# A change to a kernel

A Trainium2 kernel in Tile for eight cores. Each change is traced through the code before it is run; then its result is given, and at the end why.

## The inputs

From the reference program:

~~~python
D_MODEL = 1024
BATCH = 1
SEQ = 256
DEPTH = 1
GRID_W = 64
CTX_LEN = 256
HEAD_DIM = 64
KV_HEADS = 2
A_HEADS = 8
B_HEADS = 8
GROUP = A_HEADS // KV_HEADS
Q_BLOCK = 128
WINDOW = 128
BAND = Q_BLOCK + 2 * WINDOW
ROPE_HALF = HEAD_DIM // 2
ROPE_THETA = 10000.0
N_EXPERTS = 32
TOP_K = 4
D_EXPERT = D_MODEL
SWIGLU_ALPHA = 1.702
SWIGLU_LIMIT = 7.0
RMS_EPS = 1e-6
ATTN_SCALE = HEAD_DIM ** -0.5
NEG_INF = -1e30
KV_W = KV_HEADS * HEAD_DIM
Q_A = A_HEADS * HEAD_DIM
Q_B = B_HEADS * HEAD_DIM
KV_COLS = 4 * KV_W
IN_COLS = KV_COLS + Q_A + Q_B + 2 * D_MODEL
kernel_name = 'hybrid_gated_gqa_window_moe_dit_block'
_drawn_inputs = setup_float32
def setup_float32(seed: int = 0) -> dict:
    key = jax.random.key(0)
    ks = jax.random.split(key, 22)
    L, D = DEPTH, D_MODEL
    def nrm(k, shape, scale):
        return jax.random.normal(k, shape, jnp.float32) * scale
    return {
        'x': nrm(ks[0], (BATCH, SEQ, D), 1.0),
        'c': nrm(ks[1], (BATCH, D), 1.0),
        'ctx': nrm(ks[2], (BATCH, CTX_LEN, D), 1.0),
        'c_ctx': nrm(ks[3], (D,), 1.0),
        'w_mod': nrm(ks[4], (L, D, 6 * D), 0.5 * D ** -0.5),
        'b_mod': nrm(ks[5], (L, 6 * D), 0.01),
        'norm1_g': 1.0 + nrm(ks[6], (L, D), 0.02),
        'norm2_g': 1.0 + nrm(ks[7], (L, D), 0.02),
        'w_in': nrm(ks[8], (L, D, IN_COLS), D ** -0.5),
        'q_norm_g': 1.0 + nrm(ks[9], (L, HEAD_DIM), 0.02),
        'k_norm_g': 1.0 + nrm(ks[10], (L, HEAD_DIM), 0.02),
        'sink': nrm(ks[11], (L, B_HEADS), 0.5),
        'w_br_a': nrm(ks[12], (L, Q_A, D), Q_A ** -0.5),
        'w_br_b': nrm(ks[13], (L, Q_B, D), Q_B ** -0.5),
        'w_o': nrm(ks[14], (L, D, D), D ** -0.5),
        'w_router': nrm(ks[15], (L, D, N_EXPERTS), D ** -0.5),
        'b_router': nrm(ks[16], (L, N_EXPERTS), 0.01),
        'w_e1': nrm(ks[17], (L, N_EXPERTS, D, 2 * D_EXPERT), D ** -0.5),
        'b_e1': nrm(ks[18], (L, N_EXPERTS, 2 * D_EXPERT), 0.01),
        'w_e2': nrm(ks[19], (L, N_EXPERTS, D_EXPERT, D), D_EXPERT ** -0.5),
        'b_e2': nrm(ks[20], (L, N_EXPERTS, D), 0.01),
        'final_g': 1.0 + nrm(ks[21], (D,), 0.02),
    }
def setup_float32(seed=0):
    import zlib
    import numpy as np
    out = dict(_drawn_inputs(seed))
    spreads = {}
    factors = {'ctx': 2.775,
     'b_mod': 3.109,
     'norm1_g': 8.0,
     'norm2_g': 3.688,
     'q_norm_g': 8.0,
     'k_norm_g': 8.0,
     'sink': 8.0,
     'b_router': 4.85,
     'b_e1': 23.485,
     'b_e2': 64.0,
     'final_g': 7.346}
    for name, (base, spread) in spreads.items():
        noise = np.random.default_rng([zlib.crc32(name.encode()), seed]).standard_normal(out[name].shape)
        drawn = base * np.exp(spread * noise) if base else spread * noise
        out[name] = __import__('jax').numpy.asarray(drawn.astype(out[name].dtype))
    for name, factor in factors.items():
        out[name] = (out[name] * factor).astype(out[name].dtype)
    return out
def setup_inputs():
    return {k: jnp.asarray(v).astype(jnp.bfloat16) for k, v in setup_float32(0).items()}
~~~

## The kernel

This version passes the check below. Parts that the changes do not touch are left out, as marked.

~~~python
import numpy as np
import concourse.bass as bass
import concourse.tile as tile
from concourse import mybir
BF = mybir.dt.bfloat16
F32 = mybir.dt.float32
HF = mybir.dt.float16
AF = mybir.ActivationFunctionType
ALU = mybir.AluOpType
AX = mybir.AxisListType
CAPS = (18, 28, 37, 42)
AHEAD = 900
C = 64
NPBF = mybir.dt.np(BF) if hasattr(mybir.dt, "np") else None
def input_shard_spec():
    s = ("core_a", "core_b", "hbm")
    return {
        "w_mod": (None, None, s),
        "b_mod": (None, s),
        "sink": (None, s),
        "w_br_a": (None, None, s),
        "w_br_b": (None, None, s),
        "w_o": (None, s, None),
        "w_e1": (None, s, None, None),
        "b_e1": (None, s, None),
        "w_e2": (None, s, None, None),
    }
def _bf16(a):
    import ml_dtypes
    return np.ascontiguousarray(np.asarray(a, np.float32).astype(ml_dtypes.bfloat16))
def _constants():
    i = np.arange(128)
    ident = np.eye(128)
    upper = (i[:, None] < i[None, :]).astype(np.float32)
    blk = (i[:, None] // 4 == i[None, :] // 4).astype(np.float32)
    m0 = np.where(i[None, :] > i[:, None], -1e30, 0.0)
    m1 = np.where(i[None, :] < i[:, None], -1e30, 0.0)
    iota1 = np.tile(np.arange(1, C + 1), (128, 1))
    sel = np.zeros((128, 128))
    for q in range(4):
        sel[q, q::4] = 1.0
    cb = np.concatenate([upper, m0, m1, iota1, sel, blk], axis=1)
    inv = 10000.0 ** (-(np.arange(16, dtype=np.float64) * 2.0 / 32))
    tok = np.arange(256)
    ang = np.concatenate([(tok // 64)[:, None] * inv, (tok % 64)[:, None] * inv], axis=1)
    cos, sin = np.cos(ang), np.sin(ang)
    ct = np.zeros((256, 64))
    st = np.zeros((256, 64))
    for h in range(2):
        ct[:, 32 * h : 32 * h + 16] = ct[:, 32 * h + 16 : 32 * h + 32] = cos[:, 16 * h : 16 * h + 16]
        st[:, 32 * h : 32 * h + 16] = -sin[:, 16 * h : 16 * h + 16]
        st[:, 32 * h + 16 : 32 * h + 32] = sin[:, 16 * h : 16 * h + 16]
    cr = np.concatenate([ct[:128], ct[128:], st[:128], st[128:]], axis=1)
    return _bf16(ident), _bf16(cb), np.ascontiguousarray(cr.astype(np.float32))
def kernel(tc, ins, outs):
    nc = tc.nc
    G = [list(range(8))]
    V, S, T, P, SY = nc.vector, nc.scalar, nc.tensor, nc.gpsimd, nc.sync
    ET = mybir.EngineType
# ... lines 60 to 63 left out
    pid = SY.partition_id()
# ... lines 65 to 68 left out
    ):
        n_ps = [0]
        def ps(shape=(128, 512), dt=F32):
            n_ps[0] += 1
            return pp.tile(list(shape), dt, name=f"ps{n_ps[0]}", tag="ps")
        def t_(shape, dt, name, tag=None, bufs=1):
            return cp.tile(list(shape), dt, name=name, tag=tag or name, bufs=bufs)
        W1B, W2B = 11, 12
        def big(shape, name, dt=BF):
            return wp.tile(list(shape), dt, name=name, tag="w1", bufs=W1B)
        def mid(shape, name, dt=BF):
            return wp.tile(list(shape), dt, name=name, tag="w2", bufs=W2B)
        mhalf = t_([128, 4], F32, "mhalf")
        V.memset(mhalf[:], -0.5)
        def rsq(out, in_, eps):
            P.tensor_scalar(out, in_, eps, None, op0=ALU.add)
            P.tensor_tensor(out, out, mhalf[:, 0 : out.shape[-1]], op=ALU.pow)
        modC = t_([128, 8, 12], F32, "modC")
        yAll = t_([128, 8, 256], HF, "yAll")
        oRcv = t_([128, 8, 256], HF, "oRcv")
        h2All = t_([128, 2, 1024], BF, "h2All")
        cwRcv = t_([128, 2, 4], F32, "cwRcv")
        mRcv, fRcv = yAll, h2All[:].rearrange("p t (r n) -> p (t r) n", r=4)
        rc = [modC, yAll, oRcv, h2All, cwRcv]
        with tc.collective(replica_groups=G, shared_outs=[r[:] for r in rc], sems=7) as cc, \
             nc.allow_non_contiguous_dma("small column loads"), \
             tc.manual_schedule(engines={ET.PE, ET.Activation, ET.DVE, ET.Pool, ET.SP}):
            s_mod, s_y, s_o, s_h2, s_cw, s_m, s_f = cc.sems
            flight = []
            def ld(out, in_, kb=0):
                i_ = SY.dma_start(out=out, in_=in_)
                ahead = 0
                for j_, b in reversed(flight):
                    if ahead >= AHEAD:
                        tc.add_manual_dep(i_.ins, j_.ins.name, mybir.DependencyInfo(mybir.DependencyClass.Sync, mybir.DependencyReason.DATA), reason="bounded queue")
                        break
                    ahead += b
                if kb:
                    flight.append((i_, kb))
                return i_
            crow = t_([16, 128], BF, "crow")
            ld(crow[0:8], ins["c"][0, :].rearrange("(t p) -> t p", p=128))
# ... lines 111 to 131 left out
            n1r = t_([8, 128], BF, "n1r")
            ld(n1r[:], ins["norm1_g"][0].rearrange("(t p) -> t p", p=128))
            cr = t_(list(cr_np.shape), F32, "cr")
            ld(cr[:], cr_d[:, :], 128)
            ropeC = cr[:, 0:128].rearrange("p (t d) -> p t d", t=2)
            ropeS = cr[:, 128:256].rearrange("p (t d) -> p t d", t=2)
            gqk = t_([128, 2, 64], BF, "gqk")
            ld(gqk[:, 0], ins["q_norm_g"][:, :].to_broadcast([128, 64]))
            ld(gqk[:, 1], ins["k_norm_g"][:, :].to_broadcast([128, 64]))
            win = big([128, 8, 384], "win")
            wing = mid([128, 8, 256], "wing")
            xn = big([128, 4, 1024], "xn", HF)
            hT = big([128, 8, 512], "hT", HF)
            oP = mid([128, 2, 1024], "oP", HF)
            w_in = ins["w_in"][0].rearrange("(t p) n -> p t n", p=128)
            kvh = pid // 4
            cols = [
                (128, 64, kvh * 64), (192, 64, 256 + kvh * 64),
                (0, 64, 512 + pid * 64), (64, 64, 1024 + pid * 64),
                (256, 64, 128 + kvh * 64), (320, 64, 384 + kvh * 64),
            ]
            for o, n, src in cols:
                ld(win[:, :, o : o + n], w_in[:, :, bass.ds(src, n)], 240)
            blk_ = t_([128, 128], F32, "blk")
            idf_ = t_([128, 128], F32, "idf")
            ones_ = t_([128, 128], BF, "ones")
            blk, idf, ones = blk_[:], idf_[:], ones_[:]
            ld(cb[:], cb_d[:, :], 180)
            for g in range(2):
                ld(wing[:, :, 128 * g : 128 * g + 128], w_in[:, :, bass.ds(1536 + 1024 * g + pid * 128, 128)], 480)
                if g == 0:
                    snk = t_([128, 1], BF, "snk")
                    ld(snk[:], ins["sink"][:, :].to_broadcast([128, 1]))
            wbr = t_([128, 8, 128], BF, "wbr")
            ld(wbr[0:64], ins["w_br_a"][0].rearrange("(j p) n -> p j n", p=64), 240)
            ngb = t_([4, 2, 256], BF, "ngb")
            ld(ngb[:, 0], ins["norm2_g"][0].rearrange("(q n) -> q n", q=4))
            ld(wbr[64:128], ins["w_br_b"][0].rearrange("(j p) n -> p j n", p=64), 240)
            ld(ngb[:, 1], ins["final_g"][:].rearrange("(q n) -> q n", q=4))
            wo = t_([128, 1024], BF, "wo")
            ld(wo[:], ins["w_o"][0], 256)
            xloc = t_([128, 256], BF, "xloc")
            ld(xloc[:], ins["x"][0][bass.ds(pid * 32, 32), :].rearrange("a (q n) -> (a q) n", q=4))
            wrb = t_([128, 8, 32], BF, "wrb")
            ld(wrb[:], ins["w_router"][0].rearrange("(b p) e -> p b e", p=128), 150)
            w1t, w2t = {}, {}
            todo = []
            late = []
            for pr in range(2):
                for c in range(4):
                    todo += [(k, 2 * pr + n, c, h) for k in (1, 2) for n in range(2) for h in range(4 if k == 1 else 2)]
            fed = [0]
            gates = []
            def feed(upto=10**6):
                while todo and fed[0] < upto:
                    kd, e, c, h = todo[0]
                    if h == 0:
                        if free[kd] == 0:
                            return
                        free[kd] -= 1
                        (w1t if kd == 1 else w2t)[e, c] = big([128, 8, 512], f"w1_{e}_{c}") if kd == 1 else mid([128, 2, 1024], f"w2_{e}_{c}")
                    todo.pop(0)
                    if kd == 1:
                        i_ = ld(w1t[e, c][:, 2 * h : 2 * h + 2], ins["w_e1"][0, e].rearrange("(t p) n -> p t n", p=128)[:, 2 * h : 2 * h + 2, c * 512 : c * 512 + 512], 256)
                    else:
                        i_ = ld(w2t[e, c][:, h], ins["w_e2"][0, e, c * 256 + 128 * h : c * 256 + 128 * h + 128], 256)
                    for g in gates:
                        tc.add_manual_dep(i_.ins, g.ins.name, mybir.DependencyInfo(mybir.DependencyClass.Sync, mybir.DependencyReason.DATA), reason="behind the exchange")
                    gates.clear()
                    fed[0] += 1
                    if late:
                        late.pop(0)()
            def release(kd, n):
                free[kd] += n
                feed(cap[0])
            cap = [0]
            def gate(inst, upto):
                gates.append(inst)
                cap[0] = upto
                feed(upto)
# ... lines 212 to 221 left out
            def warm(n):
                wps = ps()
                for _ in range(n):
                    T.matmul(wps[:], lhsT=ident, rhs=wsrc[0], start=True, stop=True)
# ... lines 226 to 242 left out
            def stats(j):
                S.activation(junk[:], xs[:, j], AF.Square, accum_out=ss[:, j : j + 1])
                V.scalar_tensor_tensor(junk2[:], xs[:, j + 1], 1.0, xs[:, j + 1], op0=ALU.mult, op1=ALU.mult, accum_out=ss[:, j + 1 : j + 2])
                rsq(rs[:, j : j + 2], ss[:, j : j + 2], 1024e-6)
            def normed(j):
                for i in (j, j + 1):
                    V.tensor_scalar(xn[:, i], xs[:, i], rs[:, i : i + 1], 32.0, op0=ALU.mult, op1=ALU.mult)
# ... lines 250 to 260 left out
            i_ = cc.remote_dma_broadcast_einops(modC[:], modL[:], remote_sem=s_mod, repeat="R p f -> S p R f")
            cc.wait_inc(s_mod, i_, acquire=[modC[:]])
            release(1, 1)
            release(2, 1)
# ... lines 265 to 270 left out
            def rope_tables():
                P.tensor_copy(gall[:], gqk[:])
                for b in range(2):
                    P.tensor_copy(rv[:, :, b, :], gv[:, :, 1 - b, :])
                for i in range(2):
                    for tab, src, g in ((Ct, ropeC, gall), (St, ropeS, grot)):
                        P.tensor_tensor(tab[:, i, :, 0], g[:], src[:, i].unsqueeze(1).to_broadcast([128, 2, 64]), op=ALU.mult)
                        S.copy(tab[:, i, :, 1], src[:, i].unsqueeze(1).to_broadcast([128, 2, 64]))
# ... lines 279 to 321 left out
            def proj(i):
                pj = ps([128, 256])
                lo = 0 if i < 2 else 128
                for k in (0, 4, 1, 5, 2, 6, 3, 7):
                    T.matmul(pj[:, lo:256], lhsT=hT[:, k, i * 128 : i * 128 + 128], rhs=win[:, k, lo:256], start=(k == 0), stop=(k == 7))
                for n, h in enumerate((0, 2) if i < 2 else (2,)):
                    S.activation(jk[:], pj[:, h * 64 : h * 64 + 64], AF.Square, accum_out=ssh[:, i, n : n + 1])
                nh = 2 if i < 2 else 1
                rsq(rsh[:, i, 0:nh], ssh[:, i, 0:nh], 64e-6)
                return pj
# ... lines 332 to 347 left out
            def ctxk(i, pj):
                yb = ybs[i]
                t1 = t_([128, 64], F32, f"ck{i}", "ck", 2)
                V.tensor_scalar(t1[:], pj[:, 128:192], rsh[:, i, 0:1], 8.0, op0=ALU.mult, op1=ALU.mult)
                V.tensor_tensor(yb[:, 128:192], t1[:], gall[:, 1], op=ALU.mult)
                S.copy(yb[:, 192:256], pj[:, 192:256])
                T.transpose(ptt[:, 256 + i * 128 : 256 + i * 128 + 128], yb[:, 128:256], identh[:])
# ... lines 355 to 386 left out
            def sm_max(i, b):
                mx = t_([128, 1], F32, f"mx{i}{b}")
                nm = nms[i, b] = t_([128, 1], F32, f"nm{i}{b}")
                V.reduce_max(mx[:], pss[i, b][:], axis=AX.X)
                if b == 1:
                    V.scalar_tensor_tensor(mx[:], mx[:], 0.125, sk[:], op0=ALU.mult, op1=ALU.max)
                V.tensor_scalar(nm[:], mx[:], -0.125 if b == 0 else -1.0, None, op0=ALU.mult)
            def sm_exp(i, b):
                pe = pes[i, b] = t_([128, 512], HF, f"pe{i}{b}", "pe", 4)
                sm = sms[i, b] = t_([128, 1], F32, f"sm{i}{b}")
                S.activation(pe[:], pss[i, b][:], AF.Exp, scale=0.125, bias=nms[i, b][:], accum_out=sm[:])
                if b == 1:
                    es = t_([128, 1], F32, f"es{i}")
                    S.activation(es[:], sk[:], AF.Exp, bias=nms[i, b][:])
                    sms[i, 2] = es
            py, pz = ps([128, 256]), ps([128, 256])
            def sm_t(i, b, eng):
                ppt = ps([128, 512], HF)
                for j in range(4):
                    T.transpose(ppt[:, j * 128 : j * 128 + 128], pes[i, b][:, j * 128 : j * 128 + 128], identh[:])
                pT = pTs[i, b] = t_([128, 512], HF, f"pT{i}{b}", "pT", 3)
                eng(pT[:], ppt[:])
            ris = {}
            def sm_ri(i, b):
                sm = sms[i, b]
                if b == 1:
                    V.tensor_tensor(sm[:], sm[:], sms[i, 2][:], op=ALU.add)
                ri = ris[i, b] = t_([128, 1], F32, f"ri{i}{b}")
                V.reciprocal(ri[:], sm[:])
            def sm_z(i, b):
                T.matmul(pz[64 * b : 64 * b + 64, i * 128 : i * 128 + 128], lhsT=ris[i, b][:].to_broadcast([128, 64]), rhs=idf, start=True, stop=True)
            def sm_pv(i, b):
                sl = slice(64 * b, 64 * b + 64)
                for j in range(4):
                    T.matmul(py[sl, i * 128 : i * 128 + 128], lhsT=vv[:, j, sl], rhs=pTs[i, b][:, j * 128 : j * 128 + 128], start=(j == 0), stop=(j == 3))
            rows = t_([128, 6, 256], F32, "rows")
            bcs = []
            for v in range(4):
                if v % 2 == 0:
                    bc2 = t_([128, 2, 2, 128], F32, f"bc{v}", "gbb", 2)
                bc = bc2[:, v % 2]
                bcs.append(bc)
                for b in range(2):
                    P.tensor_copy(bc[:, b].rearrange("p (t q) -> p t q", q=4), mcv[:, 0, 8 * (v + 2) + b : 8 * (v + 2) + b + 7 : 2].unsqueeze(1).to_broadcast([128, 32, 4]))
            def row_mm(v):
                pr_ = ps([128, 2, 128])
                for b in range(2):
                    T.matmul(pr_[:, b], lhsT=bcs[v][:, b], rhs=idf, start=True, stop=True)
                return pr_
            sm_max(0, 0)
            sm_exp(0, 0)
# ... lines 438 to 462 left out
            i_ = cc.remote_dma_broadcast_einops(yAll[:], yT[:], remote_sem=s_y, repeat="R p f -> S p R f")
            cc.wait_inc(s_y, i_, acquire=[yAll[:]])
            gate(g_, CAPS[1])
            for v in range(4):
# ... lines 467 to 479 left out
            for g in range(2):
                V.tensor_copy(be1c[:, :, :, :, g, :].rearrange("p a c n j -> p a n c j"), pb1[:, g, :].rearrange("p (a n c j) -> p a n c j", a=2, n=2, c=4))
            wr = t_([128, 8, 32], F32, "wr")
            V.tensor_copy(wr[:], wrb[:])
            warm(10)
            pa, pbb = ps([128, 256]), ps([128, 256])
            for j in range(8):
                T.matmul(pa[:], lhsT=wbr[0:64, j], rhs=yAll[0:64, j], start=(j == 0), stop=(j == 7))
                T.matmul(pbb[:], lhsT=wbr[64:128, j], rhs=yAll[64:128, j], start=(j == 0), stop=(j == 7))
            ma = t_([128, 256], F32, "ma", "rt1", 2)
            mb = t_([128, 256], F32, "mb", "rt1", 2)
            mg = t_([128, 256], HF, "mg")
            V.scalar_tensor_tensor(ma[:], tg[:, 0], 1.0, pa[:], op0=ALU.add, op1=ALU.mult)
            V.scalar_tensor_tensor(mb[:], tg[:, 1], 1.0, pbb[:], op0=ALU.add, op1=ALU.mult)
            V.tensor_tensor(mg[:], ma[:], mb[:], op=ALU.add)
            mgv = mg[:].rearrange("p (i t) -> p t i", t=2)
            for i in range(2):
                for h in range(2):
                    po = ps()
                    T.matmul(po[:], lhsT=mgv[:, i, :], rhs=wo[:, h * 512 : h * 512 + 512], start=True, stop=True)
                    g_ = (V.tensor_copy if h == 0 else S.copy)(oP[:, i, h * 512 : h * 512 + 512], po[:])
            i_ = cc.remote_dma_broadcast_einops(
                oRcv[:], oP[:].rearrange("p t (q n) -> p (t q) n", q=4), remote_sem=s_o,
                rearrange="R (S p) j n -> S (p j) R n")
            cc.wait_inc(s_o, i_, acquire=[oRcv[:]])
            gate(g_, CAPS[2])
            release(2, 1)
            warm(16)
            pos = ps([128, 256])
            for r in range(8):
                T.matmul(pos[:], lhsT=identh[:], rhs=oRcv[:, r], start=(r == 0), stop=(r == 7))
            x1 = t_([128, 256], F32, "x1")
            V.scalar_tensor_tensor(x1[:], pos[:], 0.5, g1r, op0=ALU.mult, op1=ALU.mult)
            V.tensor_tensor(x1[:], x1[:], xloc[:], op=ALU.add)
            jq = t_([128, 256], F32, "jq", "rt2", 2)
            def row_rstd(x, name):
                s1 = t_([128, 1], F32, name + "s")
                V.scalar_tensor_tensor(jq[:], x[:], 1.0, x[:], op0=ALU.mult, op1=ALU.mult, accum_out=s1[:])
                pt_ = ps([128, 1])
                T.matmul(pt_[:], lhsT=blk, rhs=s1[:], start=True, stop=True)
                r1 = t_([128, 1], F32, name + "r")
                V.tensor_scalar(r1[:], pt_[:], 1.0 / 1024, 1e-6, op0=ALU.mult, op1=ALU.add)
                r2 = t_([128, 1], F32, name + "r2")
                P.tensor_tensor(r2[:], r1[:], mhalf[:, 0:1], op=ALU.pow)
                return r2
            r2 = row_rstd(x1, "n2")
            h2 = t_([128, 256], F32, "h2", "pT", 3)
            h2b = t_([128, 256], BF, "h2b")
            V.scalar_tensor_tensor(h2[:], x1[:], r2[:], A2[:], op0=ALU.mult, op1=ALU.mult)
            V.tensor_tensor(h2[:], h2[:], sh2r, op=ALU.add)
            g_ = S.copy(h2b[:], h2[:])
            i_ = cc.remote_dma_broadcast_einops(
                h2All[:].rearrange("p t (q n) -> p (t q) n", q=4), h2b[:], remote_sem=s_h2,
                repeat="R (p j) n -> S (R p) j n", sizes={"p": 16, "j": 8})
            cc.wait_inc(s_h2, i_, acquire=[h2All[:]])
            gate(g_, CAPS[3])
            ph = ps([128, 2, 128])
            for b in range(2):
                T.transpose(ph[:, b, :], h2[:, b * 128 : b * 128 + 128], idf)
            h2T = t_([128, 2, 128], F32, "h2T", "pT", 3)
            V.tensor_copy(h2T[:], ph[:])
            pl = ps([32, 32])
            hv = h2T[:].rearrange("p b (i q) -> p b q i", q=4)
            for q in range(4):
                for b in range(2):
                    T.matmul(pl[:], lhsT=hv[:, b, q, :], rhs=wr[:, q * 2 + b, :], start=(q + b == 0), stop=(q * 2 + b == 7))
            lg = t_([32, 32], F32, "lg")
            V.tensor_tensor(lg[:], pl[:], brb[:], op=ALU.add)
            m8 = t_([32, 8], F32, "m8")
            V.max(m8[:], lg[:])
            nm8 = t_([32, 1], F32, "nm8")
            V.tensor_scalar(nm8[:], m8[:, 0:1], -1.0, None, op0=ALU.mult)
            el = t_([32, 32], F32, "el")
            S.activation(el[:], lg[:], AF.Exp, bias=nm8[:])
# ... lines 554 to 557 left out
            V.reciprocal(rw[:], sw[:])
            cwn = t_([32, 32], F32, "cwn")
            g_ = V.tensor_scalar(cwn[:], cw[:], rw[:], None, op0=ALU.mult)
            i_ = cc.remote_dma_broadcast_einops(
                cwRcv[:], cwn[:], remote_sem=s_cw, rearrange="R (p t) (S e) -> S (R p) t e", sizes={"t": 2, "e": 4})
            cc.wait_inc(s_cw, i_, acquire=[cwRcv[:]])
            gate(g_, 10**6)
            warm(8)
            mk = t_([128, 8], BF, "mk")
            cwv = cwRcv[:].rearrange("p t e -> p (t e)")
            V.tensor_scalar(mk[:], cwv, 0.0, None, op0=ALU.is_gt)
            pp_ = ps([128, 8])
            T.matmul(pp_[:], lhsT=upper, rhs=mk[:], start=True, stop=False)
            T.matmul(pp_[:, 4:8], lhsT=ones, rhs=mk[:, 0:4], start=False, stop=True)
            pm_ = t_([128, 8], F32, "pm_")
            V.scalar_tensor_tensor(pm_[:], pp_[:], 1.0, mk[:], op0=ALU.add, op1=ALU.mult)
            cwh = t_([128, 8], F32, "cwh")
            V.tensor_scalar(cwh[:], cwv, 0.5, None, op0=ALU.mult)
            sel = t_([128, 2, 4, C], BF, "sel", "pe", 4)
            selw = t_([128, 2, 4, C], BF, "selw", "pe", 4)
            def mk_sel(pr):
                for i in range(2):
                    for e in (2 * pr, 2 * pr + 1):
                        a = i * 4 + e
                        V.tensor_scalar(sel[:, i, e], iota1, pm_[:, a : a + 1], None, op0=ALU.is_equal)
            xgs = []
            for pr in range(2):
                xg = t_([128, 8, 2 * C], BF, f"xg{pr}", ("Ct", "St")[pr])
                xgs.append(xg)
                mk_sel(pr)
                for k2 in range(2):
                    pgx = ps([128, 4, 2 * C])
                    for kk in range(4):
                        k = k2 * 4 + kk
                        for i in range(2):
                            T.matmul(pgx[:, kk], lhsT=h2All[:, i, k * 128 : k * 128 + 128], rhs=sel[:, i, 2 * pr : 2 * pr + 2].rearrange("p e s -> p (e s)"), start=(i == 0), stop=(i == 1))
                    (V.tensor_copy if k2 % 2 == 0 else S.copy)(xg[:, k2 * 4 : k2 * 4 + 4], pgx[:])
            for i in range(2):
                for e in range(4):
                    a = i * 4 + e
                    P.tensor_scalar(selw[:, i, e], sel[:, i, e], cwh[:, a : a + 1], None, op0=ALU.mult)
            selT = t_([128, 2, 2, 128], BF, "selT", "pe", 4)
            pst = ps([128, 2, 2, 128], BF)
            for pr in range(2):
                for i in range(2):
                    T.transpose(pst[:, pr, i], selw[:, i, 2 * pr : 2 * pr + 2].rearrange("p e s -> p (e s)"), ident)
            S.copy(selT[:], pst[:])
            pct = ps([32, 32])
            T.transpose(pct[:], cwn[:], idf[0:32, 0:32])
            c4 = t_([32, 4, 32, 4], BF, "c4", "pe", 4)
            V.memset(c4[:], 0.0)
            for q in range(4):
                V.tensor_copy(c4[:, q, :, q], pct[:])
            pbi = ps([128, 256])
            for q in range(4):
                T.matmul(pbi[:], lhsT=c4[:, q].rearrange("e i q -> e (i q)"), rhs=be2[:, q * 256 : q * 256 + 256], start=(q == 0), stop=(q == 3))
            x1b = t_([128, 256], F32, "x1b")
            V.tensor_tensor(x1b[:], pbi[:], g2r, op=ALU.mult)
            V.tensor_tensor(x1b[:], x1b[:], x1[:], op=ALU.add)
            pout = [ps() for _ in range(4)]
            acts, py2 = {}, {}
            def gemm1(pr, c):
                pu = ps([128, 2, 2, 2, C])
                for n in range(2):
                    e = 2 * pr + n
                    w1v = w1t[e, c][:].rearrange("p k (j g) -> p k g j", g=2)
                    for g in range(2):
                        for j in range(2):
                            for k in range(8):
                                T.matmul(pu[:, n, g, j], lhsT=w1v[:, k, g, j * 128 : j * 128 + 128], rhs=xgs[pr][:, k, n * C : n * C + C], start=(k == 0), stop=(k == 7))
                    release(1, 1)
                gb = t_([128, 2, 2, 2, C], F32, f"gb{pr}{c}", "gbb", 2)
                V.tensor_tensor(gb[:].rearrange("p n g j s -> p (n g j) s"), pu[:].rearrange("p n g j s -> p (n g j) s"),
                                be1c[:, pr, c].rearrange("p n g j -> p (n g j)").unsqueeze(2).to_broadcast([128, 8, C]), op=ALU.add)
                V.tensor_scalar(gb[:, :, 0], gb[:, :, 0], 7.0, None, op0=ALU.min)
                tt = t_([128, 2, 2, C], F32, f"tt{pr}{c}", "tt", 2)
                S.activation(tt[:], gb[:, :, 0], AF.Tanh, scale=0.851)
                V.tensor_scalar(gb[:, :, 1], gb[:, :, 1], 7.0, -7.0, op0=ALU.min, op1=ALU.max)
                V.scalar_tensor_tensor(gb[:, :, 1], gb[:, :, 1], 1.0, gb[:, :, 0], op0=ALU.add, op1=ALU.mult)
                a_ = acts[pr, c] = t_([128, 2, 2, C], BF, f"act{pr}{c}", "act", 2)
                V.scalar_tensor_tensor(a_[:], tt[:], 1.0, gb[:, :, 1], op0=ALU.add, op1=ALU.mult)
            def gemm2(pr, c):
                if c == 0:
                    py2[pr] = [ps(), ps()]
                for j in range(2):
                    for h in range(2):
                        for n in range(2):
                            e = 2 * pr + n
                            T.matmul(py2[pr][h][n * 64 : n * 64 + 64, :], lhsT=acts[pr, c][:, n, j], rhs=w2t[e, c][:, j, h * 512 : h * 512 + 512],
                                     start=(c + j == 0), stop=(c == 3 and j == 1))
                release(2, 2)
            def combine(pr):
                y2 = t_([128, 1024], BF, f"y2{pr}", "junk2", 1)
                for h in range(2):
                    (V.tensor_copy if h == 0 else S.copy)(y2[:, h * 512 : h * 512 + 512], py2[pr][h][:])
                for i in range(2):
                    for h in range(2):
                        T.matmul(pout[i * 2 + h][:], lhsT=selT[:, pr, i], rhs=y2[:, h * 512 : h * 512 + 512], start=(pr == 0), stop=(pr == 1))
            steps = [(pr, c) for pr in range(2) for c in range(4)]
            for n, (pr, c) in enumerate(steps):
                gemm1(pr, c)
                if n:
                    gemm2(*steps[n - 1])
                if n == 4:
                    combine(0)
            gemm2(1, 3)
            combine(1)
            mP = mid([128, 2, 1024], "mP", HF)
            for i in range(2):
                for h in range(2):
                    (V.tensor_copy if h == 0 else S.copy)(mP[:, i, h * 512 : h * 512 + 512], pout[i * 2 + h][:])
            i_ = cc.remote_dma_broadcast_einops(
                mRcv[:], mP[:].rearrange("p t (q n) -> p (t q) n", q=4), remote_sem=s_m,
                rearrange="R (S p) j n -> S (p j) R n")
            cc.wait_inc(s_m, i_, acquire=[mRcv[:]])
            pms = ps([128, 256])
            for r in range(8):
                T.matmul(pms[:], lhsT=identh[:], rhs=mRcv[:, r], start=(r == 0), stop=(r == 7))
            x2 = t_([128, 256], F32, "x2", "rt1", 2)
            V.tensor_tensor(x2[:], pms[:], g2r, op=ALU.mult)
            V.tensor_tensor(x2[:], x2[:], x1b[:], op=ALU.add)
            rf = row_rstd(x2, "nf")
            fo = t_([128, 256], BF, "fo")
            V.scalar_tensor_tensor(fo[:], x2[:], rf[:], fgr, op0=ALU.mult, op1=ALU.mult)
            i_ = cc.remote_dma_broadcast_einops(fRcv, fo[:], remote_sem=s_f, repeat="R p f -> S p R f")
            cc.wait_inc(s_f, i_, acquire=[fRcv])
            SY.dma_start(out=outs[0][0].rearrange("(r a) (q n) -> (a q) r n", r=8, q=4), in_=fRcv)
~~~

## The check

Each version is built for the chip and then run in the instruction-level simulator with its race detector on. The run must end, and the outputs must be finite and agree with the reference within bounds. A version can fail by a data race, a semaphore race, a deadlock, NaN or inf, wrong values, a read of memory that it has not written, or a refusal by the build. The simulator fills memory that was never written with NaN and refuses most reads of bytes that still belong to an earlier tile. Tile gives a tile its slot at its first write; tiles of one tag take their slots in the order in which the code first writes them, while other ready work may be reordered; a deadlock over slots is found when the kernel is built.

## Change 1, to the kernel above

~~~diff
--- before.py
+++ after.py
@@ -11,6 +11,7 @@
 CAPS = (18, 28, 37, 42)
 AHEAD = 900
 C = 64
+LIMIT = C
 NPBF = mybir.dt.np(BF) if hasattr(mybir.dt, "np") else None
 def input_shard_spec():
     s = ("core_a", "core_b", "hbm")
@@ -32,13 +33,13 @@
     i = np.arange(128)
     ident = np.eye(128)
     upper = (i[:, None] < i[None, :]).astype(np.float32)
-    blk = (i[:, None] // 4 == i[None, :] // 4).astype(np.float32)
+    blk = (i[:, None] % 32 == i[None, :] % 32).astype(np.float32)
     m0 = np.where(i[None, :] > i[:, None], -1e30, 0.0)
     m1 = np.where(i[None, :] < i[:, None], -1e30, 0.0)
     iota1 = np.tile(np.arange(1, C + 1), (128, 1))
     sel = np.zeros((128, 128))
     for q in range(4):
-        sel[q, q::4] = 1.0
+        sel[q, 32 * q : 32 * q + 32] = 1.0
     cb = np.concatenate([upper, m0, m1, iota1, sel, blk], axis=1)
     inv = 10000.0 ** (-(np.arange(16, dtype=np.float64) * 2.0 / 32))
     tok = np.arange(256)
@@ -86,14 +87,14 @@
         modC = t_([128, 8, 12], F32, "modC")
         yAll = t_([128, 8, 256], HF, "yAll")
         oRcv = t_([128, 8, 256], HF, "oRcv")
-        h2All = t_([128, 2, 1024], BF, "h2All")
+        h2All = t_([128, 4, 2, 256], BF, "h2All")
         cwRcv = t_([128, 2, 4], F32, "cwRcv")
-        mRcv, fRcv = yAll, h2All[:].rearrange("p t (r n) -> p (t r) n", r=4)
+        mRcv, fRcv = yAll, h2All[:].rearrange("p q t n -> p (q t) n")
         rc = [modC, yAll, oRcv, h2All, cwRcv]
-        with tc.collective(replica_groups=G, shared_outs=[r[:] for r in rc], sems=7) as cc, \
+        with tc.collective(replica_groups=G, shared_outs=[r[:] for r in rc], sems=9) as cc, \
              nc.allow_non_contiguous_dma("small column loads"), \
              tc.manual_schedule(engines={ET.PE, ET.Activation, ET.DVE, ET.Pool, ET.SP}):
-            s_mod, s_y, s_o, s_h2, s_cw, s_m, s_f = cc.sems
+            s_mod, s_y, s_o, s_h2, s_cw, s_m, s_m2, s_f, s_f2 = cc.sems
             flight = []
             def ld(out, in_, kb=0):
                 i_ = SY.dma_start(out=out, in_=in_)
@@ -142,7 +143,7 @@
             wing = mid([128, 8, 256], "wing")
             xn = big([128, 4, 1024], "xn", HF)
             hT = big([128, 8, 512], "hT", HF)
-            oP = mid([128, 2, 1024], "oP", HF)
+            oP = mid([128, 4, 2, 256], "oP", HF)
             w_in = ins["w_in"][0].rearrange("(t p) n -> p t n", p=128)
             kvh = pid // 4
             cols = [
@@ -171,15 +172,18 @@
             wo = t_([128, 1024], BF, "wo")
             ld(wo[:], ins["w_o"][0], 256)
             xloc = t_([128, 256], BF, "xloc")
-            ld(xloc[:], ins["x"][0][bass.ds(pid * 32, 32), :].rearrange("a (q n) -> (a q) n", q=4))
+            for q in range(4):
+                ld(xloc[32 * q : 32 * q + 32], ins["x"][0][bass.ds(pid * 32, 32), q * 256 : q * 256 + 256])
             wrb = t_([128, 8, 32], BF, "wrb")
             ld(wrb[:], ins["w_router"][0].rearrange("(b p) e -> p b e", p=128), 150)
             w1t, w2t = {}, {}
             todo = []
             late = []
-            for pr in range(2):
-                for c in range(4):
-                    todo += [(k, 2 * pr + n, c, h) for k in (1, 2) for n in range(2) for h in range(4 if k == 1 else 2)]
+            order = [(k, pr, c) for pr in range(2) for c in range(4) for k in (1, 2)]
+            order[13:15] = order[14:12:-1]
+            for k, pr, c in order[:15]:
+                todo += [(k, 2 * pr + n, c, h) for n in range(2) for h in range(4 if k == 1 else 2)]
+            todo += [(2, 2 + n, 3, h) for h in range(2) for n in range(2)]
             fed = [0]
             gates = []
             def feed(upto=10**6):
@@ -193,6 +197,8 @@
                     todo.pop(0)
                     if kd == 1:
                         i_ = ld(w1t[e, c][:, 2 * h : 2 * h + 2], ins["w_e1"][0, e].rearrange("(t p) n -> p t n", p=128)[:, 2 * h : 2 * h + 2, c * 512 : c * 512 + 512], 256)
+                    elif (e // 2, c) == (1, 3):
+                        i_ = ld(w2t[e, c][:, :, 512 * h : 512 * h + 512], ins["w_e2"][0, e, 768:1024, 512 * h : 512 * h + 512].rearrange("(j p) n -> p j n", p=128), 256)
                     else:
                         i_ = ld(w2t[e, c][:, h], ins["w_e2"][0, e, c * 256 + 128 * h : c * 256 + 128 * h + 128], 256)
                     for g in gates:
@@ -427,7 +433,7 @@
                 bc = bc2[:, v % 2]
                 bcs.append(bc)
                 for b in range(2):
-                    P.tensor_copy(bc[:, b].rearrange("p (t q) -> p t q", q=4), mcv[:, 0, 8 * (v + 2) + b : 8 * (v + 2) + b + 7 : 2].unsqueeze(1).to_broadcast([128, 32, 4]))
+                    P.tensor_copy(bc[:, b].rearrange("p (q t) -> p q t", q=4), mcv[:, 0, 8 * (v + 2) + b : 8 * (v + 2) + b + 7 : 2].unsqueeze(2).to_broadcast([128, 4, 32]))
             def row_mm(v):
                 pr_ = ps([128, 2, 128])
                 for b in range(2):
@@ -491,16 +497,17 @@
             mg = t_([128, 256], HF, "mg")
             V.scalar_tensor_tensor(ma[:], tg[:, 0], 1.0, pa[:], op0=ALU.add, op1=ALU.mult)
             V.scalar_tensor_tensor(mb[:], tg[:, 1], 1.0, pbb[:], op0=ALU.add, op1=ALU.mult)
-            V.tensor_tensor(mg[:], ma[:], mb[:], op=ALU.add)
-            mgv = mg[:].rearrange("p (i t) -> p t i", t=2)
+            tk = "p (s t i) -> p t s i"
+            mgv = mg[:].rearrange("p (t s i) -> p t s i", t=2, s=8)
+            V.tensor_tensor(mgv, ma[:].rearrange(tk, t=2, s=8), mb[:].rearrange(tk, t=2, s=8), op=ALU.add)
             for i in range(2):
                 for h in range(2):
                     po = ps()
-                    T.matmul(po[:], lhsT=mgv[:, i, :], rhs=wo[:, h * 512 : h * 512 + 512], start=True, stop=True)
-                    g_ = (V.tensor_copy if h == 0 else S.copy)(oP[:, i, h * 512 : h * 512 + 512], po[:])
+                    T.matmul(po[:], lhsT=mg[:, i * 128 : i * 128 + 128], rhs=wo[:, h * 512 : h * 512 + 512], start=True, stop=True)
+                    g_ = (V.tensor_copy if h == 0 else S.copy)(oP[:, 2 * h : 2 * h + 2, i], po[:].rearrange("p (q n) -> p q n", q=2))
             i_ = cc.remote_dma_broadcast_einops(
-                oRcv[:], oP[:].rearrange("p t (q n) -> p (t q) n", q=4), remote_sem=s_o,
-                rearrange="R (S p) j n -> S (p j) R n")
+                oRcv[:], oP[:].rearrange("p q t n -> p (q t) n"), remote_sem=s_o,
+                rearrange="R (S p) j n -> S (j p) R n")
             cc.wait_inc(s_o, i_, acquire=[oRcv[:]])
             gate(g_, CAPS[2])
             release(2, 1)
@@ -529,8 +536,8 @@
             V.tensor_tensor(h2[:], h2[:], sh2r, op=ALU.add)
             g_ = S.copy(h2b[:], h2[:])
             i_ = cc.remote_dma_broadcast_einops(
-                h2All[:].rearrange("p t (q n) -> p (t q) n", q=4), h2b[:], remote_sem=s_h2,
-                repeat="R (p j) n -> S (R p) j n", sizes={"p": 16, "j": 8})
+                h2All[:].rearrange("p q t n -> p (q t) n"), h2b[:], remote_sem=s_h2,
+                repeat="R (j p) n -> S (R p) j n", sizes={"p": 16, "j": 8})
             cc.wait_inc(s_h2, i_, acquire=[h2All[:]])
             gate(g_, CAPS[3])
             ph = ps([128, 2, 128])
@@ -539,10 +546,9 @@
             h2T = t_([128, 2, 128], F32, "h2T", "pT", 3)
             V.tensor_copy(h2T[:], ph[:])
             pl = ps([32, 32])
-            hv = h2T[:].rearrange("p b (i q) -> p b q i", q=4)
             for q in range(4):
                 for b in range(2):
-                    T.matmul(pl[:], lhsT=hv[:, b, q, :], rhs=wr[:, q * 2 + b, :], start=(q + b == 0), stop=(q * 2 + b == 7))
+                    T.matmul(pl[:], lhsT=h2T[:, b, 32 * q : 32 * q + 32], rhs=wr[:, q * 2 + b, :], start=(q + b == 0), stop=(q * 2 + b == 7))
             lg = t_([32, 32], F32, "lg")
             V.tensor_tensor(lg[:], pl[:], brb[:], op=ALU.add)
             m8 = t_([32, 8], F32, "m8")
@@ -559,7 +565,7 @@
             cwn = t_([32, 32], F32, "cwn")
             g_ = V.tensor_scalar(cwn[:], cw[:], rw[:], None, op0=ALU.mult)
             i_ = cc.remote_dma_broadcast_einops(
-                cwRcv[:], cwn[:], remote_sem=s_cw, rearrange="R (p t) (S e) -> S (R p) t e", sizes={"t": 2, "e": 4})
+                cwRcv[:], cwn[:], remote_sem=s_cw, rearrange="R (t p) (S e) -> S (R p) t e", sizes={"t": 2, "e": 4})
             cc.wait_inc(s_cw, i_, acquire=[cwRcv[:]])
             gate(g_, 10**6)
             warm(8)
@@ -571,6 +577,9 @@
             T.matmul(pp_[:, 4:8], lhsT=ones, rhs=mk[:, 0:4], start=False, stop=True)
             pm_ = t_([128, 8], F32, "pm_")
             V.scalar_tensor_tensor(pm_[:], pp_[:], 1.0, mk[:], op0=ALU.add, op1=ALU.mult)
+            pcn = ps([128, 4])
+            for i in range(2):
+                T.matmul(pcn[:], lhsT=ones, rhs=mk[:, 4 * i : 4 * i + 4], start=(i == 0), stop=(i == 1))
             cwh = t_([128, 8], F32, "cwh")
             V.tensor_scalar(cwh[:], cwv, 0.5, None, op0=ALU.mult)
             sel = t_([128, 2, 4, C], BF, "sel", "pe", 4)
@@ -590,7 +599,7 @@
                     for kk in range(4):
                         k = k2 * 4 + kk
                         for i in range(2):
-                            T.matmul(pgx[:, kk], lhsT=h2All[:, i, k * 128 : k * 128 + 128], rhs=sel[:, i, 2 * pr : 2 * pr + 2].rearrange("p e s -> p (e s)"), start=(i == 0), stop=(i == 1))
+                            T.matmul(pgx[:, kk], lhsT=h2All[:, k // 2, i, k % 2 * 128 : k % 2 * 128 + 128], rhs=sel[:, i, 2 * pr : 2 * pr + 2].rearrange("p e s -> p (e s)"), start=(i == 0), stop=(i == 1))
                     (V.tensor_copy if k2 % 2 == 0 else S.copy)(xg[:, k2 * 4 : k2 * 4 + 4], pgx[:])
             for i in range(2):
                 for e in range(4):
@@ -604,19 +613,23 @@
             S.copy(selT[:], pst[:])
             pct = ps([32, 32])
             T.transpose(pct[:], cwn[:], idf[0:32, 0:32])
-            c4 = t_([32, 4, 32, 4], BF, "c4", "pe", 4)
-            V.memset(c4[:], 0.0)
-            for q in range(4):
-                V.tensor_copy(c4[:, q, :, q], pct[:])
+            cT = t_([32, 32], BF, "cT", "n1r")
+            V.tensor_copy(cT[:], pct[:])
             pbi = ps([128, 256])
             for q in range(4):
-                T.matmul(pbi[:], lhsT=c4[:, q].rearrange("e i q -> e (i q)"), rhs=be2[:, q * 256 : q * 256 + 256], start=(q == 0), stop=(q == 3))
+                T.matmul(pbi[32 * q : 32 * q + 32], lhsT=cT[:], rhs=be2[:, q * 256 : q * 256 + 256], start=True, stop=True)
+            cmx = t_([128, 1], F32, "cmx")
+            cmi = t_([128, 1], mybir.dt.int32, "cmi")
+            V.reduce_max(cmx[:], pcn[:], axis=AX.X)
+            V.tensor_copy(cmi[:], cmx[:])
             x1b = t_([128, 256], F32, "x1b")
             V.tensor_tensor(x1b[:], pbi[:], g2r, op=ALU.mult)
             V.tensor_tensor(x1b[:], x1b[:], x1[:], op=ALU.add)
+            count = nc.values_load(cmi[0:1, 0:1], engines=[ET.PE, ET.Activation, ET.DVE, ET.Pool], min_val=0, max_val=256)
             pout = [ps() for _ in range(4)]
             acts, py2 = {}, {}
-            def gemm1(pr, c):
+            def gemm1(pr, c, xg=None):
+                xg = xg or xgs[pr]
                 pu = ps([128, 2, 2, 2, C])
                 for n in range(2):
                     e = 2 * pr + n
@@ -624,7 +637,7 @@
                     for g in range(2):
                         for j in range(2):
                             for k in range(8):
-                                T.matmul(pu[:, n, g, j], lhsT=w1v[:, k, g, j * 128 : j * 128 + 128], rhs=xgs[pr][:, k, n * C : n * C + C], start=(k == 0), stop=(k == 7))
+                                T.matmul(pu[:, n, g, j], lhsT=w1v[:, k, g, j * 128 : j * 128 + 128], rhs=xg[:, k, n * C : n * C + C], start=(k == 0), stop=(k == 7))
                     release(1, 1)
                 gb = t_([128, 2, 2, 2, C], F32, f"gb{pr}{c}", "gbb", 2)
                 V.tensor_tensor(gb[:].rearrange("p n g j s -> p (n g j) s"), pu[:].rearrange("p n g j s -> p (n g j) s"),
@@ -636,49 +649,98 @@
                 V.scalar_tensor_tensor(gb[:, :, 1], gb[:, :, 1], 1.0, gb[:, :, 0], op0=ALU.add, op1=ALU.mult)
                 a_ = acts[pr, c] = t_([128, 2, 2, C], BF, f"act{pr}{c}", "act", 2)
                 V.scalar_tensor_tensor(a_[:], tt[:], 1.0, gb[:, :, 1], op0=ALU.add, op1=ALU.mult)
-            def gemm2(pr, c):
+            def gemm2(pr, c, hs=(0, 1)):
                 if c == 0:
                     py2[pr] = [ps(), ps()]
-                for j in range(2):
-                    for h in range(2):
+                for h in hs:
+                    for j in range(2):
+                        for n in range(2):
+                            T.matmul(py2[pr][h][n * 64 : n * 64 + 64, :], lhsT=acts[pr, c][:, n, j], rhs=w2t[2 * pr + n, c][:, j, h * 512 : h * 512 + 512],
+                                     start=(c + j == 0), stop=(c == 3 and j == 1))
+                    release(2, 1)
+            def combine(pr, h, y2, sl, first):
+                for m, eng in enumerate((V.tensor_copy, S.copy)):
+                    o = h * 512 + m * 256
+                    eng(y2[:, o : o + 256], py2[pr][h][:, m * 256 : m * 256 + 256])
+                for i in range(2):
+                    T.matmul(pout[i * 2 + h][:], lhsT=selT[:, sl, i], rhs=y2[:, h * 512 : h * 512 + 512], start=first, stop=False, skip_group_check=True)
+            def y2_(pr):
+                return t_([128, 1024], BF, f"y2{pr}", "junk2", 1)
+            def overflow():
+                xg = xgs[0]
+                V.tensor_scalar(pm_[:], pm_[:], float(-C), None, op0=ALU.add)
+                for pr in range(2):
+                    mk_sel(pr)
+                    for i in range(2):
+                        for e in (2 * pr, 2 * pr + 1):
+                            a = i * 4 + e
+                            V.tensor_scalar(selw[:, i, e], sel[:, i, e], cwh[:, a : a + 1], None, op0=ALU.mult)
+                    for k2 in range(2):
+                        pgx = ps([128, 4, 2 * C])
+                        for kk in range(4):
+                            k = k2 * 4 + kk
+                            for i in range(2):
+                                T.matmul(pgx[:, kk], lhsT=h2All[:, k // 2, i, k % 2 * 128 : k % 2 * 128 + 128], rhs=sel[:, i, 2 * pr : 2 * pr + 2].rearrange("p e s -> p (e s)"), start=(i == 0), stop=(i == 1))
+                        V.tensor_copy(xg[:, k2 * 4 : k2 * 4 + 4], pgx[:])
+                    pst = ps([128, 2, 128], BF)
+                    for i in range(2):
+                        T.transpose(pst[:, i], selw[:, i, 2 * pr : 2 * pr + 2].rearrange("p e s -> p (e s)"), ident)
+                    V.tensor_copy(selT[:, 0], pst[:])
+                    for c in range(4):
                         for n in range(2):
                             e = 2 * pr + n
-                            T.matmul(py2[pr][h][n * 64 : n * 64 + 64, :], lhsT=acts[pr, c][:, n, j], rhs=w2t[e, c][:, j, h * 512 : h * 512 + 512],
-                                     start=(c + j == 0), stop=(c == 3 and j == 1))
-                release(2, 2)
-            def combine(pr):
-                y2 = t_([128, 1024], BF, f"y2{pr}", "junk2", 1)
-                for h in range(2):
-                    (V.tensor_copy if h == 0 else S.copy)(y2[:, h * 512 : h * 512 + 512], py2[pr][h][:])
-                for i in range(2):
+                            w1t[e, c], w2t[e, c] = ov1[n], ov2[n]
+                            P.dma_start(out=ov1[n][:], in_=ins["w_e1"][0, e].rearrange("(t p) n -> p t n", p=128)[:, :, c * 512 : c * 512 + 512])
+                            P.dma_start(out=ov2[n][:], in_=ins["w_e2"][0, e, c * 256 : c * 256 + 256].rearrange("(j p) n -> p j n", p=128))
+                        gemm1(pr, c, xg)
+                        gemm2(pr, c)
+                    y2 = y2_(pr)
                     for h in range(2):
-                        T.matmul(pout[i * 2 + h][:], lhsT=selT[:, pr, i], rhs=y2[:, h * 512 : h * 512 + 512], start=(pr == 0), stop=(pr == 1))
+                        combine(pr, h, y2, 0, False)
             steps = [(pr, c) for pr in range(2) for c in range(4)]
             for n, (pr, c) in enumerate(steps):
                 gemm1(pr, c)
                 if n:
                     gemm2(*steps[n - 1])
                 if n == 4:
-                    combine(0)
-            gemm2(1, 3)
-            combine(1)
-            mP = mid([128, 2, 1024], "mP", HF)
-            for i in range(2):
-                for h in range(2):
-                    (V.tensor_copy if h == 0 else S.copy)(mP[:, i, h * 512 : h * 512 + 512], pout[i * 2 + h][:])
-            i_ = cc.remote_dma_broadcast_einops(
-                mRcv[:], mP[:].rearrange("p t (q n) -> p (t q) n", q=4), remote_sem=s_m,
-                rearrange="R (S p) j n -> S (p j) R n")
-            cc.wait_inc(s_m, i_, acquire=[mRcv[:]])
+                    y2 = y2_(0)
+                    for h in range(2):
+                        combine(0, h, y2, 0, True)
+                    assert not todo
+                    ov1 = [big([128, 8, 512], f"ov1{i}") for i in range(2)]
+                    ov2 = [mid([128, 2, 1024], f"ov2{i}") for i in range(2)]
+                    keep = dict(w1t), dict(w2t), dict(acts), dict(py2)
+                    with tc.If(count > LIMIT):
+                        with tc.For_i(1, 256 // C):
+                            overflow()
+                    for d, k_ in zip((w1t, w2t, acts, py2), keep):
+                        d.update(k_)
+            mP = mid([128, 4, 2, 256], "mP", HF)
+            y2 = y2_(1)
+            for h in range(2):
+                gemm2(1, 3, (h,))
+                combine(1, h, y2, 1, False)
+                for i, eng in enumerate((V.tensor_copy, S.copy)):
+                    eng(mP[:, 2 * h : 2 * h + 2, i], pout[i * 2 + h][:].rearrange("p (q n) -> p q n", q=2))
+                sm_ = (s_m, s_m2)[h]
+                half = mRcv[64 * h : 64 * h + 64]
+                i_ = cc.remote_dma_broadcast_einops(half, mP[:, 2 * h : 2 * h + 2].rearrange("p q t n -> p (q t) n"), remote_sem=sm_, rearrange="R (S p) j n -> S (j p) R n")
+                cc.wait_inc(sm_, i_, acquire=[half])
             pms = ps([128, 256])
-            for r in range(8):
-                T.matmul(pms[:], lhsT=identh[:], rhs=mRcv[:, r], start=(r == 0), stop=(r == 7))
+            for h in range(2):
+                hs = slice(64 * h, 64 * h + 64)
+                for r in range(8):
+                    T.matmul(pms[hs], lhsT=identh[hs, hs], rhs=mRcv[hs, r], start=(r == 0), stop=(r == 7))
             x2 = t_([128, 256], F32, "x2", "rt1", 2)
             V.tensor_tensor(x2[:], pms[:], g2r, op=ALU.mult)
             V.tensor_tensor(x2[:], x2[:], x1b[:], op=ALU.add)
             rf = row_rstd(x2, "nf")
             fo = t_([128, 256], BF, "fo")
             V.scalar_tensor_tensor(fo[:], x2[:], rf[:], fgr, op0=ALU.mult, op1=ALU.mult)
-            i_ = cc.remote_dma_broadcast_einops(fRcv, fo[:], remote_sem=s_f, repeat="R p f -> S p R f")
-            cc.wait_inc(s_f, i_, acquire=[fRcv])
-            SY.dma_start(out=outs[0][0].rearrange("(r a) (q n) -> (a q) r n", r=8, q=4), in_=fRcv)
+            for h in range(2):
+                hs = slice(64 * h, 64 * h + 64)
+                i_ = cc.remote_dma_broadcast_einops(fRcv[hs], fo[hs], remote_sem=(s_f, s_f2)[h], repeat="R p f -> S p R f")
+                cc.wait_inc((s_f, s_f2)[h], i_, acquire=[fRcv[hs]])
+            ov = outs[0][0].rearrange("(r a) (q n) -> q a r n", r=8, q=4)
+            for q in range(4):
+                SY.dma_start(out=ov[q], in_=fRcv[32 * q : 32 * q + 32])
~~~

### Trace

**Step 1. Hunks.**
- `LIMIT = C` is added. `blk` and the `sel` matrix move to row order q*32+a.
- `h2All` and `oP` become [128,4,2,256], `fRcv` is a new view, and semaphores go from 7 to 9.
- `xloc` is loaded in four DMAs. The load order swaps entries 13 and 14, and the last w2 tiles load by column halves.
- `bc` goes to (q t), `mg` is permuted, and the o, h2 and cw exchange patterns change. Router slices are contiguous.
- `pcn` (PSUM), `cT` (tag n1r), `cmx`, `cmi` and `count` are new. `c4` is gone; `pbi` is written per quadrant.
- `gemm2` runs by h, and `combine` is per h. `overflow()` sits under `tc.If`/`tc.For_i`, with `ov1`, `ov2`.
- The m and f exchanges are split in halves, and the output goes in four DMAs.

**Step 2. Row order of the shard.** Local token a = t*16+p, quarter q, row q*32+a. `xloc[32*q : 32*q+32]` gets columns q*256 onward: row 33 is q=1, a=1. `bc` as (q t) gives column q*32+t, and `row_mm` moves it to that row. `sel[q, 32q:32q+32]` agrees. `blk` with `% 32` sums rows 1, 33, 65, 97, the four quarters of token 1. Rope and the left-out A2 lines are not judged.

**Step 3. Exchange o.** Does `mg` carry the right token? `ma` index s*32+t*16+i goes to (t s i), i having 256/16 = 16 values. `mg[:, 128*i:...]` then gives partition s*16+p for t=i. `oP[:, 2h:2h+2, i]` takes [128,2,256]; `po` split (q n) matches. "(S p) j n -> S (j p) R n", j=q*2+t, lands at q*32+t*16+p, the row of step 2.

**Step 4. Exchanges h2 and cw.** Source row j*16+p, j=(q t), lands in `h2All[R*16+p, q, t]`. The gather for k=5 reads `h2All[:, 2, i, 128:256]`, columns 640..767 of the token. Correct. `h2T[:, b, 32q:32q+32]` yields logits in row a. "(t p)" puts a=t*16+p at partition R*16+p, index t. This matches `h2All`, so the ranks and `selT` agree with the gather.

**Step 5. Bias term.** `cT` is [32 experts, 32 tokens]; `pbi[32q:32q+32]` gets a K=32, M=32 product, each with start=True. A `first_mm` clears its bank only over the quadrants written, as the Trainium skill's PSUM page measures, so q=1 leaves q=0 alone. All four use row tile 0 and different column tiles, which that page allows in one bank. `cT` needs 64 bytes per partition in tag n1r, whose first tile has 256; n1r's printed user was the norm1 load, long before.

**Step 6. Count.** `pcn` sums `mk[:,0:4]` and `mk[:,4:8]` through ones, giving the token count per expert on every partition. `reduce_max` writes `cmx`, the copy writes `cmi`, then `values_load` reads it. Each is written before read, the range is 0..256, and VectorE may read PSUM.

**Step 7. Load order and slots.** Items 12..15 are (1,1,2),(2,1,2),(1,1,3),(2,1,3); `order[14:12:-1]` yields items 14 then 13. The last entries run h=0 for n=0,1, then h=1, so each tile is created at h=0. The halves cover rows 768..1023, columns 0..511 and 512..1023.
`release(2,1)` after h=0 is early: both w2 tiles are still read for h=1. Could a load take a live slot? The slot itself frees only after all accessors; SP waits and PE goes on, without needing that load. No cycle.
`assert not todo`: by n=4, gemm1 has released 10 w1 and gemm2 8 w2, against 16 each; only 6 and 8 more are needed from pools of 11 and 12. The initial `free` is left out, so this is likely rather than proved.
At the If, six w1 tiles of pr=1 remain, leaving 5 for `ov1`; eight w2 remain, leaving 4 for `ov2`.

**Step 8. PSUM and tags in overflow.** Four `pout` plus two `py2` leave two of eight banks for `pgx`, `pst`, `pu` in turn. `acts[1,0]` is live across the If, so one "act" slot is left; gemm1 then gemm2 in sequence needs one. `xgs[0]` had its last reader in gemm1(0,3); `xgs[1]` is untouched. `selT[:,0]` is rewritten after combine(0); `selT[:,1]` survives for combine(1). "pe" holds three tiles where it held four.

**Step 9. Names after the If.** `keep` restores `w1t`, `w2t`, `acts`; `py2[1]` is rebuilt by gemm2(1,0). `pm_` falls by 64 per trip over trips 1, 2, 3, covering ranks 65..256. An unselected token has pm_ = 0, then negative, never matching iota. With 256*4/32 = 32 tokens per expert on average and the earlier version right at 64 slots, the branch is probably not taken. SP is absent from the count's engines, and the body prints no SP instruction: `feed` finds `todo` empty and the loads go through `P.dma_start`.

**Step 10. pout accumulation.** combine(0) has start=True for each of four banks; overflow and combine(1) have start=False. The bits stay set from combine(0), so later products add. Each bank has one group. stop=False throughout has no chip effect, and `skip_group_check` is given. V and S copy halves of one `py2` bank; Tile orders two engines on one bank of a tensor.

**Step 11. Halved m exchange.** Half h sends q=2h, 2h+1: 4 j × 16 p = 64 rows to `mRcv[64h:64h+64]`, row q*32+t*16+p. `s_m` and `s_m2` have one broadcast and one wait each. yAll's readers, `pa`/`pbb`, precede this core's o send, which every m sender has awaited.

**Step 12. pms.** h=0 uses rows 0..63 and output 0..63; h=1 uses rows 64..127 and output 64..127, in one bank. Is this a collision between row tiles? The PSUM page quotes AWS that different row tiles may not access one bank at once; its measured error is for one bank × quadrant, and it says different quadrants of a bank are free. Here quadrants 0-1 and 2-3 never meet. A stricter per-bank check would object, so this remains a risk.

**Step 13. f exchange.** A sender needs both m halves from every core before `fo`. This core's halves follow its PE reads of `h2All`, overflow included, so the arriving `fRcv` bytes overwrite nothing still wanted. The view (q t) has 8 entries, used as R. Output q reads rows 32q..32q+31, each under its half's wait; `ov[q]` is [32,8,256], matching.

**Step 14. Weighing.** No certain fault was found. The layouts agree end to end. The riskiest new access is `pms[hs]` from two row tiles in one bank, closed by `hs` selecting separate quadrants; next is the conditional loop under manual scheduling, closed by `keep` and the slot counts. A pass is forecast, with a bank conflict or a build refusal as the likelier failures.

Verdict before the run: it passes the check (chance of passing: 73 in 100).

### Result

The version deadlocked.

~~~text
concourse.bass_interp.DeadlockException: Deadlock detected!
Tile act00_1560 (needed by I-1438, BassTileConditionalBlock from kernel.py::713) is waiting for a slot of tag 'act' of pool 'cst' (bufs=2); only 1 of that tag's slots is held (by act10_1415), but this control-flow block can't start until as many are free as its body uses.
If the tiles on a line above must be live at the same time, raise bufs= for their tag or give some of them another tag.
Core 0, ins I-2227, InstMatmult from kernel.py::640 deadlocked waiting for instruction I-2136, InstMatmult from kernel.py::640 to start in instruction I-2227
Core 0, ins I-2227, InstMatmult from kernel.py::640 deadlocked waiting for instruction I-1438, BassTileConditionalBlock from kernel.py::713 to start in instruction I-2227
Core 0, ins I-2228, InstMatmult from kernel.py::640 deadlocked waiting for instruction I-2136, InstMatmult from kernel.py::640 to start in instruction I-2228
Core 0, ins I-2231, InstMatmult from kernel.py::640 deadlocked waiting for instruction I-2230, InstMatmult from /op
~~~

## Trying a fix

The message names `act00_1560`, needed by the conditional block I-1438, and tag `act` with bufs=2. One slot is held by `act10_1415`, yet the block cannot start until as many are free as its body uses. `gemm1(1, 0)` writes `act10` before the If, and `gemm2(1, 0)` reads it only after, at n == 5, so that slot stays held. The body calls `gemm1` eight times; one free slot is too few, so it uses both. The I-2227 and I-2228 matmuls only wait behind the block. Step 8 counted one slot as enough; the `gemm1` call in `overflow` set this off. The body's activations need slots that nothing live across the If holds. Tag `pT` has three, whose printed users `pT`, `h2` and `h2T` are finished. Raising `act` to 3 might raise the body's use too.

~~~diff
--- before.py
+++ after.py
@@ -630,4 +630,5 @@
             acts, py2 = {}, {}
             def gemm1(pr, c, xg=None):
+                atag, abufs = ("pT", 3) if xg else ("act", 2)
                 xg = xg or xgs[pr]
                 pu = ps([128, 2, 2, 2, C])
@@ -648,5 +649,5 @@
                 V.tensor_scalar(gb[:, :, 1], gb[:, :, 1], 7.0, -7.0, op0=ALU.min, op1=ALU.max)
                 V.scalar_tensor_tensor(gb[:, :, 1], gb[:, :, 1], 1.0, gb[:, :, 0], op0=ALU.add, op1=ALU.mult)
-                a_ = acts[pr, c] = t_([128, 2, 2, C], BF, f"act{pr}{c}", "act", 2)
+                a_ = acts[pr, c] = t_([128, 2, 2, C], BF, f"act{pr}{c}", atag, abufs)
                 V.scalar_tensor_tensor(a_[:], tt[:], 1.0, gb[:, :, 1], op0=ALU.add, op1=ALU.mult)
             def gemm2(pr, c, hs=(0, 1)):
~~~

The body then writes no tile of tag `act`, so `act10` can stay live across the If. The three `pT` slots are free by then, and 512 bytes per partition fit slots sized by 1024-byte tiles, so no space is added. The other tags that the body uses pass by count, but tag `ps` is less sure: four `pout` banks are held, and the body may ask for more than the rest. That, and the two row tiles of `pms`, are the remaining risks. Chance of passing: 66 in 100.

The patched version was refused by the build.

~~~text
ValueError: tc.If if_I-1438: instruction I-4453 in arm block tile_context_88_test_kernel_if_I-1438_true executes on engine SP, but the condition value is only available on Activation, DVE, PE, Pool — engines without the condition value skip the If's arms entirely, so this work would never execute and anything synchronizing with it would deadlock at the join. Make the condition value available on SP (e.g. values_load(..., engines=...) or alloc_registers(..., engines=...) that include it), or move this work out of the If.
~~~

### A second try, on top of the first

The first fault is gone: no tile of tag `act` waits any more, and a second fault that it hid now shows. The build reports that I-4453, in the true arm of the If I-1438, executes on SP, while the condition is available only on Activation, DVE, PE and Pool. That is the `engines=` list of the `values_load` that makes `count`; change 1 wrote it. `overflow` prints no SP instruction: its loads are `P.dma_start`, and `feed` finds `todo` empty. The arm also holds `tc.For_i(1, 256 // C)`, whose default back edge is a barrier of all engines, so SP has a part there; that I-4453 is such a part is likely. Step 9 missed it. SP needs the condition, so the repair adds `ET.SP` to the list. Leaving out the loop would undo the later trips.

~~~diff
--- before.py
+++ after.py
@@ -626,5 +626,5 @@
             V.tensor_tensor(x1b[:], pbi[:], g2r, op=ALU.mult)
             V.tensor_tensor(x1b[:], x1b[:], x1[:], op=ALU.add)
-            count = nc.values_load(cmi[0:1, 0:1], engines=[ET.PE, ET.Activation, ET.DVE, ET.Pool], min_val=0, max_val=256)
+            count = nc.values_load(cmi[0:1, 0:1], engines=[ET.PE, ET.Activation, ET.DVE, ET.Pool, ET.SP], min_val=0, max_val=256)
             pout = [ps() for _ in range(4)]
             acts, py2 = {}, {}
~~~

All five engines then hold the condition and can enter the arm and its loop together. New is that SP waits for `cmi` before its later loads. The loads ahead of it wait for slots whose readers precede the read of `count`, and `cmi` needs no later load, so no cycle is seen. The slot message is past, which speaks for the bank counts too. Left are a race or fault inside the loop and the two row tiles of `pms`. Chance of passing: 77 in 100.

The patched version passed the check.

The pass confirms that moving the body's activations to `pT` and giving SP the condition suffice together; no run shows which instruction I-4453 was, whether `act` at three slots would have failed, or that the simulator entered the arm, and nothing ran on a chip. The patch cures the fault for the check and keeps the change whole.

## Why change 1 failed

Two rules of the build decide the case. The first is in the message: a conditional is scheduled as a unit and, where a tag has a slot held by a tile that the body does not use and none held by the body's own tiles, as `act` here, starts only with as many slots of that tag free as its body uses, even if the body's tiles could follow one another in one slot. Before the change no conditional stood between `gemm1(1, 0)` and its `gemm2`, so the two "act" slots were enough.

The second rule showed once the slots were no longer short: an engine without the condition value skips the arms, so none of an arm's instructions may be on it. A `tc.For_i` ends each trip by default in a barrier of all engines with a reset of semaphores, which brings in SP though `overflow()` prints no work for it. Before the change the printed code had neither a conditional nor a runtime loop, so no engine list had to match.

On a chip. The build stops while the instructions are being ordered, so no program exists and nothing reaches a chip.

The trace in hindsight. Step 8 went wrong: "one "act" slot is left; gemm1 then gemm2 in sequence needs one". It found the held tile and the single free slot, then assumed that the body could pass that slot from one act tile to the next. Whether a conditional may start with fewer free slots than its body uses was never asked.

Step 9 is right that `keep` restores `acts`, but that restores Python names only and frees no slot. It also saw that SP is absent from the count's engines, and cleared this by the instructions that the body prints. What `tc.For_i` itself puts on every engine was not counted.

Step 14 then closed the conditional with "`keep` and the slot counts", though the act count was the first to fail. It did name a build refusal among the likelier failures.

The risk that step 12 left open, `pms[hs]` in two row tiles, stands unchanged in the patched version, which passed.

To carry over. When a Tile conditional is inserted where tiles that its body does not use stay live across it, as in a software-pipelined loop, count for each tag of such tiles the slots that they hold, and require that the remaining slots cover all that the body uses, not just the one it needs at a time. If the arm holds a runtime loop, give the condition to every engine that the loop's back edge involves, not only to those whose work is printed.
